# A change to a kernel

A Trainium2 kernel in raw Bass. Each change is traced through the code before it is run; then its result is given, and at the end why.

## The inputs

From the reference program:

~~~python
D_MODEL = 2048
BATCH = 1
SEQ = 256
DEPTH = 1
HEAD_DIM = 128
GRID_W = 64
Q_BLOCK = 128
EPS = 1e-6
A_HEADS = D_MODEL // (2 * HEAD_DIM)
A_KV_HEADS = A_HEADS // 4
A_GROUP = A_HEADS // A_KV_HEADS
A_ROPE_THETA = 10000.0
AXIAL_DIM = HEAD_DIM // 2
B_VDIM = 2 * HEAD_DIM
B_HEADS = D_MODEL // (2 * B_VDIM)
PARTIAL_ROPE_DIM = HEAD_DIM // 4
PARTIAL_ROPE_THETA = 500000.0
A_Q = A_HEADS * HEAD_DIM
A_KV = A_KV_HEADS * HEAD_DIM
B_QK = B_HEADS * 2 * HEAD_DIM
B_V = B_HEADS * B_VDIM
D_IN = A_Q + 2 * A_KV + 2 * B_QK + B_V
D_MIX = A_Q + B_V
D_FF = 5632
DEPTH_2 = 2
CTX_LEN = 256
POOL_WIDTH = D_MODEL // 4
CONV_WIDTH = D_MODEL // 4
NA_WIDTH = D_MODEL - POOL_WIDTH - CONV_WIDTH
MIX_WIDTH = POOL_WIDTH + NA_WIDTH + CONV_WIDTH
POOL_WINDOWS = (2, 4, 8, 16)
POOL_GROUP = POOL_WIDTH // len(POOL_WINDOWS)
NA_HEAD_DIM = 64
NA_HEADS = NA_WIDTH // NA_HEAD_DIM
NA_KH = 8
NA_KW = 16
ROPE_THETA = 10000.0
CONV_K = 31
NORM_EPS = 1e-6
LN_EPS = 1e-5
OFF_A_V = 0
def setup_inputs(seed=0):
    out = dict(first_inputs(seed))
    for name, value in second_inputs(seed + 1).items():
        if name != "x":
            out[name + "_2"] = value
    return out
def setup_inputs(seed=0):
    import zlib
    import numpy as np
    out = dict(_drawn_inputs(seed))
    spreads = {}
    factors = {'ffn1_norm': 5.081,
     'mix_norm': 3.025,
     'a_q_norm': 8.0,
     'a_k_norm': 8.0,
     'b_q_norm': 4.934,
     'b_k_norm': 4.578,
     'b_subln': 5.887,
     'ffn2_norm': 8.0,
     'out_norm': 2.875,
     'ctx_2': 2.794,
     'b_mod_2': 8.0,
     'norm_g_2': 8.0,
     'pool_scale_2': 4.243,
     'na_rpb_2': 24.703,
     'conv_dw_b_2': 57.762,
     'conv_ln_g_2': 42.021,
     'conv_ln_b_2': 64.0,
     'conv_pw_b_2': 60.247,
     'final_norm_g_2': 21.201}
    for name, (base, spread) in spreads.items():
        noise = np.random.default_rng([zlib.crc32(name.encode()), seed]).standard_normal(out[name].shape)
        drawn = base * np.exp(spread * noise) if base else spread * noise
        out[name] = __import__('jax').numpy.asarray(drawn.astype(out[name].dtype))
    for name, factor in factors.items():
        out[name] = (out[name] * factor).astype(out[name].dtype)
    return out
~~~

## The kernel

This version passes the check below. Parts that the changes do not touch are left out, as marked.

~~~python
from contextlib import ExitStack
import numpy as np
import concourse.bass as bass
from concourse import mybir
F32 = mybir.dt.float32
F32R = mybir.dt.float32r
ACT = mybir.ActivationFunctionType
ALU = mybir.AluOpType
AX = mybir.AxisListType.X
P = 128
D = 2048
KT = D // P
L = 256
CH = 512
# ... lines 15 to 19 left out
A_HEADS, B_HEADS = 8, 4
# ... lines 21 to 23 left out
GRID = 64
NB = 192
# ... lines 26 to 32 left out
LOOK = 2
RING = 4
# ... lines 35 to 63 left out
def bias_rows(rpb):
# ... lines 65 to 69 left out
    first = np.clip(q_col - 8, 0, GRID - 16)
# ... lines 71 to 77 left out
        self.pieces, self.taken, self.groups, self.fulls, self.turns = pieces, taken, groups, fulls, turns
def build(nc, a, out, xs_dram, gate_rows):
    ctx = ExitStack()
    with ctx:
        sem_names = """raw0 raw1 raw2 raw3 hi_made lo_made pieces_used acc_done acc_taken tp_done tg_full tg_hi
# ... lines 83 to 89 left out
        S = {n: ctx.enter_context(nc.semaphore(n)) for n in sem_names}
        base = (nc.sbuf_base + 63) // 64 * 64
        top = [base]
        def at(name, offset, shape, dt=F32):
            top[0] = max(top[0], base + offset + 4 * int(np.prod(shape[1:])))
            return nc.alloc_sbuf_tensor_at(name, shape, dt, offset=base + offset)
        K1 = 1024
# ... lines 97 to 99 left out
        H = 32 * K1
        Q = 96 * K1
# ... lines 102 to 137 left out
        qkvg = at("qkvg", Q, [P, 4, 4, 2 * CH])
# ... lines 139 to 148 left out
        ya = at("ya", Q + 83 * K1, [P, 4, CH])
        gC = at("gC", Q + 91 * K1, [P, 4, CH])
        rot = at("rot", Q + 99 * K1, [P, 2, 2, L])
# ... lines 152 to 158 stand in the diff
        sT = at("sT", Q + 64 * K1, [P, 4, CH])
        cpw = at("cpw", Q + 73 * K1, [P, 4, CH])
        cpb = at("cpb", Q + 99 * K1, [P, CH])
        ball = at("ball", H + 39 * K1, [P, NA_H * 6 * GRID + L])
# ... lines 163 to 169 left out
        ident = keep("ident", [P, P])
# ... lines 171 to 190 left out
        mx = keep("mx", [P, 2, 2])
# ... lines 192 to 203 left out
        acc = [ctx.enter_context(nc.psum_tensor(f"acc{i}", [P, CH], F32)) for i in range(4)]
        tp = [ctx.enter_context(nc.psum_tensor(f"tp{i}", [P, CH], F32)) for i in range(2)]
        cgw = ctx.enter_context(nc.psum_tensor("cgw", [P, 2, CH], F32))
        cg = [cgw[:, i, :] for i in range(2)]
        phases = {}
        total = [0, 0, 0, 0, 0]
        def phase(name, pieces, taken, groups, fulls=0, turns=None):
# ... lines 211 to 231 left out
        for ly in range(2):
# ... lines 233 to 244 left out
        TG = ((1, 0, 0, 0), (1, 1, 2, 1), (0, 0, 8, 0), (2, 0, 4, 1), (2, 1, 6, 0), (3, 0, 18, 1), (3, 1, 20, 0),
# ... lines 246 to 277 left out
            m, q = divmod(g, 4)
            return 2 * m + q % 2, q // 2
        def kt_of(n):
# ... lines 281 to 287 stand in the diff
            return acc[e] if g % 2 == 0 else cg[e]
        def side_bank(ly, t):
            return (cg[0], cg[1], tp[0], tp[1])[t] if ly == 0 else tp[t]
# ... lines 291 to 296 left out
        def piece_of(ly, first, t):
            return first + (2 if ly else 1) * t
# ... lines 299 to 304 left out
        O_TURNED = (0, 1, 2, 3, 12, 13, 14, 15)
# ... lines 306 to 318 left out
        def first_bank(nt, c):
            return 2 * (c % 2) if nt == 2 else 0
# ... lines 321 to 325 left out
        def raw_piece(g):
            u, half = spot(g)
            return raw[:, u % RING, half * CH:(half + 1) * CH]
        def hi_piece(act, g):
            u, half = spot(g)
# ... lines 331 to 345 left out
        def chunk_pieces(pe, src, nt, p0, kts, bank, free, after=None, before=None, apart=False, between=None):
# ... lines 347 to 351 left out
            def low_product(j, t):
                last = mm_low(pe, bank[t][:], src(0, kt_of(j), t), (p0 + j) % RING, j == kts - 1)
                if j == kts - 1 and t < nt - 1:
                    last.then_inc(S["acc_done"], 1)
                if t == nt - 1:
                    last.then_inc(S["pieces_used"], 1)
# ... lines 358 to 390 left out
        def bank_done(eng, ph, nt, c, t, kts=16):
            if t < nt - 1:
                eng.wait_ge(S["acc_done"], ph.done + (nt - 1) * c + t + 1)
            else:
                eng.wait_ge(S["pieces_used"], ph.pieces + kts * (c + 1))
# ... lines 396 to 409 left out
        def pair_cols(lap, u, off, width):
            first = lap * P + (u * P + off)
            return slice(first, first + width)
        def na_groups(step, nt):
            for g in range(1, 8 * len(kinds_of(nt)) // 2 + 1):
                step(g)
# ... lines 416 to 430 left out
        def o_total(n):
            return B_HEADS + 8 * (3 if n > 0 else 0) + 8 * (2 if n > 1 else 0)
# ... lines 433 to 518 left out
        def _(act):
# ... lines 520 to 594 left out
            def stream(p0, chunks, kts=16, last=False, after=None):
                for c in range(chunks):
                    for j in range(LOOK, kts + (0 if last and c == chunks - 1 else LOOK)):
                        hi_piece(act, p0 + kts * c + j)
                        if after:
                            after(c, j)
# ... lines 601 to 792 left out
            units = 0
            for ly in range(2):
                nt = NT[ly]
                z_side = (ca0_side, ca1_side)[ly]
                def ca_side(c, j, ly=ly, nt=nt, z_side=z_side):
                    z_side(c, j)
                    ph = phases[f"ca{ly}"]
                    if c in (2, 4) and 5 <= j < 5 + nt:
# ... lines 801 to 804 left out
                        else:
                            act.activation(ca[:, 4, t], ca[:, 4, t], ACT.Silu).then_inc(S["ag_made"], 1)
# ... lines 807 to 814 left out
                    if (c, j) in pool_places(ly)[1]:
                        g = pool_places(ly)[1].index((c, j))
                        act.wait_ge(S["pl_done"], 4 * ly + g + 1)
                        act.activation(pdT[:, g, 0:nt * P], cg[g % 2][:, 0:nt * P], ACT.Copy).then_inc(S["pl_taken"], 1)
# ... lines 819 to 821 left out
                def gate_c(c, j, ly=ly, nt=nt):
                    if c == 0 and 5 <= j < 5 + nt:
                        act.wait_ge(S["acc_taken"], phases[f"ca{ly}"].taken + 5 * nt)
                        act.activation(gC[:, j - 5], ca[:, 2, j - 5], ACT.Silu).then_inc(S["gc_made"], 1)
# ... lines 826 to 831 left out
                def conv_silu(t, ly=ly, k0=k0):
                    act.wait_ge(S["cz_done"], k0 + t + 1)
                    for c in range(4):
                        ins = act.activation(sT[:, t, c * P:(c + 1) * P], side_bank(ly, t)[:, c * P:(c + 1) * P], ACT.Silu,
# ... lines 836 to 845 stand in the diff
                        turn_columns(2 * (p - 4))
                        turn_columns(2 * (p - 4) + 1)
                    if p == 15:
# ... lines 849 to 863 stand in the diff
                    if kinds[u % U][1] < 2:
                        act.activation(pr[:, s, 0:NK], pr[:, s, 0:NK], ACT.Exp, bias=nm4[:, s, 0:1], scale=-1.0,
                                       accum_out=sm4[:, s, 0:1]).then_inc(S["p_made"], 1)
# ... lines 867 to 872 left out
                def na_pt(u):
                    act.wait_ge(S["pt_done"], u0 + u + 1)
                    act.wait_ge(S["o_done"], 12 + v0 + max(u // 2 - 1, 0))
                    w = NK if kinds[u % U][1] < 2 else 2 * L
                    act.activation(pt[:, u % 4, 0:w], tp[u % 2][:, 0:w], ACT.Copy).then_inc(S["pt_taken"], 1)
                def step(g):
# ... lines 879 to 885 left out
                G = U // 2
# ... lines 887 to 892 left out
                def o_hi(n, ly=ly, nt=nt):
                    ph, dst = phases[f"mx{ly}"], hT[0][:, kt_of(n), 0:nt * P]
                    if n in O_TURNED:
                        k = O_TURNED.index(n)
                        act.wait_ge(S["tp_done"], ph.turns + k + 1)
                        act.activation(dst, o_bank(nt, k), ACT.Copy).then_inc(S["tg_hi"], 1)
                    else:
                        act.wait_ge(S["o_taken"], o_total(ly + 1))
# ... lines 901 to 936 left out
        def _(dve):
# ... lines 938 to 940 left out
            def group_lo(g, dst, dst_hi, src):
                dve.wait_ge(S["tg_hi"], g + 1)
                dve.tensor_tensor(dst, src, dst_hi, ALU.subtract).then_inc(S["tg_lo"], 1)
# ... lines 944 to 952 left out
            def x_lo(ph, v, c):
                for f in range(2):
                    dve.wait_ge(S["tg_hi"], ph.groups + 2 * c + f + 1)
# ... lines 956 to 960 left out
                    ins.then_inc(S["tg_lo"], 1)
# ... lines 962 to 983 left out
            def z_full(ph, src, n, streams):
                f0 = ph.fulls + later(streams)
                wait(dve, "tg_lo", ph.groups - ph.fulls + f0 + n - 1)
# ... lines 987 to 989 left out
            def z_lo(ph, n, streams):
                kt = kt_of(n)
                dve.wait_ge(S["tg_hi"], ph.groups + later(streams) + n + 1)
# ... lines 993 to 997 left out
                ins.then_inc(S["tg_lo"], 1)
# ... lines 999 to 1009 left out
            def gate_up(ph, gates, ly, extra):
# ... lines 1011 to 1014 left out
                for c in range(FC):
# ... lines 1016 to 1023 left out
                    for t in range(2):
                        dve.wait_ge(S["gate_act"], gates + 2 * c + t + 1)
# ... lines 1026 to 1034 left out
            def down_proj(ph, ly, after, apart=False):
                for c in range(4):
# ... lines 1037 to 1042 left out
                    for t in range(1 if apart and c == 3 else 0, 2):
                        down_take(ph, c, t)
            def both_chunks(ph, take, after):
                for p in range(LOOK, 32 + LOOK):
                    lo_piece(dve, ph.pieces + p)
                    c = 0 if p < 16 + LOOK else 1
                    after(c, p - 16 * c)
                    if p == 30:
                        dve.wait_ge(S["acc_done"], ph.done + 1)
                        take(0, 0)
                        dve.wait_ge(S["pieces_used"], ph.pieces + 28)
                        take(0, 1)
                dve.wait_ge(S["acc_done"], ph.done + 2)
# ... lines 1056 to 1062 stand in the diff
                        if extra:
# ... lines 1064 to 1070 stand in the diff
            dve.memset(dw[:], 0.0).then_inc(S["cols_taken"], 1)
            dve.wait_ge(S["cols_taken"], 2)
            dve.wait_ge(S["cols_made"], 1)
            dve.tensor_copy(vec[:], acc[0][:, 0:NV]).then_inc(S["cols_taken"], 1)
            for j in range(LOOK):
# ... lines 1076 to 1078 left out
            def rows_take():
                dve.wait_ge(S["cols_made"], 2)
                for dst, c0, c1 in ((bmod[:], 0, 96), (cvec[:], 96, 120), (dw[:, 0, 0:124], P, P + 124),
                                    (dw[:, 1, 0:124], 2 * P, 2 * P + 124)):
                    dve.tensor_copy(dst, tp[0][:, c0:c1]).then_inc(S["cols_taken"], 1)
# ... lines 1084 to 1198 left out
                dve.tensor_copy(ob[:, h], tp[1][:].rearrange("p (t n) -> p t n", n=L)).then_inc(S["o_taken"], 1)
# ... lines 1200 to 1289 left out
                dve.tensor_tensor(xv, acc[2 * (c % 2) + t][:], xv, ALU.add).then_inc(S["acc_taken"], 1)
# ... lines 1291 to 1377 left out
                    dve.tensor_tensor(xv, tm3[:], xv, ALU.add).then_inc(S["acc_taken"], 1)
# ... lines 1379 to 1392 left out
            units = 0
            for ly in range(2):
                nt = NT[ly]
                def ca_take(i, t, ly=ly, nt=nt):
                    if i == 0 and t == 0:
                        dve.wait_ge(S["xs_out"], XS_OUT[ly])
                    dve.tensor_copy(ca[:, CA[i][1], t], acc[first_bank(nt, i) + t][:]).then_inc(S["acc_taken"], 1)
                z_side = (ca0_side, ca1_side)[ly]
                def ca_side(c, j, ly=ly, nt=nt, z_side=z_side):
# ... lines 1402 to 1410 left out
                    if c == 4 and j in ((9, 10, 14, 15) if ly == 0 else (14, 15)):
# ... lines 1412 to 1417 left out
                        dve.tensor_tensor(ya[:, t], ya[:, t], ca[:, 4, t], ALU.mult).then_inc(S["py_taken"], 1)
# ... lines 1419 to 1423 left out
                def rope(c, j, ly=ly):
# ... lines 1425 to 1451 left out
                def conv_gate(t, ly=ly, nt=nt):
# ... lines 1453 to 1456 left out
                    if t:
                        dve.wait_ge(S["yc_made"], (4 if ly else 0) + t)
# ... lines 1459 to 1466 left out
                    ins.then_inc(S["yc_made"], 1)
                def conv_end(c, j, ly=ly, nt=nt):
# ... lines 1469 to 1481 left out
                for nm_, c0, n_, snt in SEGS[ly]:
# ... lines 1483 to 1489 left out
                    def take4(i, t, c0=c0, nm_=nm_, snt=snt):
                        if nm_ == "q":
                            dve.tensor_scalar(qk2[:, 0, 4 * i + t, 0:nt * P], turned_bank(ly, nm_, t), NA_D ** -0.5, None,
                                              ALU.mult).then_inc(S["acc_taken"], 1)
                        elif nm_ == "k":
                            dve.tensor_copy(qk2[:, 1, 4 * i + t], turned_bank(ly, nm_, t)).then_inc(S["acc_taken"], 1)
                        else:
# ... lines 1497 to 1503 stand in the diff
                G = U // 2
                def na_max(u):
                    s = u % 4
                    e, t = kinds[u % U]
                    dve.wait_ge(S["s_done"], 16 + u0 + u + 1)
                    if u == 0:
                        dve.wait_ge(S["nil_made"], ly + 1)
                    if u % (2 * U) == 0:
                        dve.wait_ge(S[f"bias_in{u // U // 2}"], 16 * (ly + 1))
                    if t < 2:
                        first = (2 * (2 * (u // U) + e) + t) * NB
                        w = ball[:, first:first + NB]
                        both = bass.AP(tensor=w.tensor, offset=w.offset, ap=[w.ap[0], [2 * NA_H * NB - first, 2], [1, NB]])
                        dve.tensor_tensor_reduce(pr[:, s, 0:NK].rearrange("p (s n) -> p s n", n=NB),
                                                 score_bank(u // 2, e)[:, 0:NK].rearrange("p (s n) -> p s n", n=NB), both, -1.0, 3e38,
                                                 ALU.add, ALU.min, nm4[:, s, 0:1]).then_inc(S["m_ready"], 1)
                    else:
                        for k in range(2):
                            cols = slice(k * L, (k + 1) * L)
                            ins = dve.tensor_tensor_reduce(pr[:, s, cols], score_bank(u // 2, e)[:, cols], nil, -1.0, 3e38, ALU.add, ALU.min,
                                                           nm4[:, s, k:k + 1])
                        ins.then_inc(S["m_ready"], 1)
                def na_gate(g):
# ... lines 1527 to 1533 stand in the diff
                    for k in range(n):
                        gv = qkvg[:, 3, t + k, g // G * P:(g // G + 1) * P].rearrange("p (e d) -> p e d", d=NA_D)
                        ins = dve.tensor_tensor(gv, gv, rr4[:, s:s + 2, k:k + 1].broadcast_to([P, 2, NA_D]), ALU.mult)
                    ins.then_inc(S["gr_made"], 1)
                def na_out(g):
                    t = kinds[2 * g % U][1]
                    n = 2 if t == 2 else 1
                    cols = slice(g % 2 * L, g % 2 * L + n * P)
                    block = qkvg[:, 3, t:t + n, g // G * P:(g // G + 1) * P]
                    dve.wait_ge(S["gt_done"], v0 + g + 1)
                    dve.tensor_copy(block, tok_tiles(acc[3][:, cols])).then_inc(S["gt_taken"], 1)
                    dve.wait_ge(S["o_done"], 12 + v0 + g + 1)
                    dve.wait_ge(S["gt_taken"], v0 + g + 1)
# ... lines 1547 to 1562 stand in the diff
                    if n in O_TURNED:
                        dve.tensor_tensor(low, o_bank(nt, O_TURNED.index(n)), high.bitcast(F32),
                                          ALU.subtract).then_inc(S["tg_lo"], 1)
# ... lines 1566 to 1573 stand in the diff
                        if i == 0:
                            dve.wait_ge(S["x4r_in"], 32 if ly == 0 else 48)
                        dve.wait_ge(S[f"gat_in{i}"], 16 * (ly + 1))
                    dve.wait_ge(S["acc_taken"], phases[f"o2{ly}"].taken + t - 1 + nt * i)
                    dve.tensor_tensor(tm2[:, t % 2], acc[first_bank(nt, i) + t][:], gatb[:, t // 2, cols], ALU.mult)\
# ... lines 1579 to 1586 left out
                        dve.tensor_tensor(xv, tm2[:, t % 2], xv, ALU.add).then_inc(S["acc_taken"], 1)
# ... lines 1588 to 1626 left out
        def _(pe):
# ... lines 1628 to 1644 left out
            def begin(ph):
                pe.wait_ge(S["tg_lo"], ph.groups)
                wait(pe, "acc_taken", ph.taken)
            def x_turn(ph, c, ready=None):
                if ready:
                    ready()
                for f in range(2):
                    wait(pe, "tg_lo", ph.groups + 2 * c + f - 1 if c else ph.groups)
# ... lines 1653 to 1656 left out
                    ins.then_inc(S["tp_done"], 1)
            def h_ready(nph, kt):
                pe.wait_ge(S["tg_lo"], nph.groups + kt // 2 + 1)
            def gate_up(ph, nph, gates, turn):
                def u_turn(c):
                    pe.wait_ge(S["acc_taken"], ph.taken + 2 * c + 2)
                    pe.wait_ge(S["cols_taken"], 7)
                    for f in range(2):
                        pe.wait_ge(S["tg_lo"], ph.groups + 2 * c + f - 1)
# ... lines 1666 to 1669 left out
                        ins.then_inc(S["tp_done"], 1)
                for c in range(FC):
                    p0 = ph.pieces + 32 * c
                    for j in range(32):
                        kt, half = spot(j)
# ... lines 1675 to 1677 left out
                        for t in range(2):
                            if kt == 0 and c == 0:
                                wait(pe, "acc_taken", ph.taken - 3 + 2 * half + t)
                            elif kt == 0 and half == 0:
                                pe.wait_ge(S["gate_act"], gates + 2 * (c - 1) + t + 1)
# ... lines 1683 to 1686 left out
                            if kt == KT - 1:
                                pe.wait_ge(S["lo_made"], p0 + j + 1)
                                last = mm_low(pe, acc[2 * half + t][:], h1[0][:, kt, t * P:(t + 1) * P],
                                              (p0 + j) % RING, True)
                                if t == 0:
                                    last.then_inc(S["acc_done"], 1)
                        if kt < KT - 1:
                            pe.wait_ge(S["lo_made"], p0 + j + 1)
                            for t in range(2):
                                last = mm_low(pe, acc[2 * half + t][:], h1[0][:, kt, t * P:(t + 1) * P],
                                              (p0 + j) % RING, False)
                        last.then_inc(S["pieces_used"], 1)
# ... lines 1699 to 1703 left out
            def down_proj(ph, gates, u_turn, after, apart=False):
                def last_rows(j):
                    pe.wait_ge(S["tg_lo"], ph.groups - (2 if kt_of(j) < FT - 4 else 0))
# ... lines 1707 to 1710 left out
                for c in range(4):
                    def free(t, c=c):
                        if c == 0:
                            pe.wait_ge(S["gate_act"], gates + 2 * FC)
# ... lines 1715 to 1719 left out
            def turned_stream(ph, ly, nm_, chunks, w, free):
                for c in range(chunks):
# ... lines 1722 to 1729 left out
                    def low_product(j, b):
                        last = pe.matmul(turned_bank(ly, nm_, b), lo[:, (p0 + j) % RING, b * P:(b + 1) * P],
                                         hT[0][:, kt_of(j), 0:w], start=False, stop=j == 15)
                        if j == 15 and b < 3:
                            last.then_inc(S["acc_done"], 1)
                        if b == 3:
                            last.then_inc(S["pieces_used"], 1)
# ... lines 1737 to 1748 left out
                                low_product(j, b)
            def pair_stream(ph, src, chunks, after):
                for c in range(chunks):
# ... lines 1752 to 1763 stand in the diff
                        wait(pe, "acc_taken", ph.taken + 2 * (c - 2) + t + 1)
                    def used(h, kt, t, c=c):
                        if c == 0 and ready and (h, t) == (0, 0):
                            ready(kt)
                        return src(h, kt, t)
                    chunk_pieces(pe, used, 2, ph.pieces + 16 * c, 16, acc[2 * (c % 2):2 * (c % 2) + 2], free,
                                 lambda j, c=c: after(c, j))
            def h1_tile(h, kt, t):
                return h1[h][:, kt, t * P:(t + 1) * P]
            def hT_tile(h, kt, t):
# ... lines 1774 to 1777 left out
            pe.transpose(acc[0][:, 0:NV], vrow[:], ident[0:NV, 0:NV]).then_inc(S["cols_made"], 1)
# ... lines 1779 to 1783 left out
            def rows_turn():
                pe.wait_ge(S["tg_lo"], phases["n1"].groups + 7)
# ... lines 1786 to 1803 left out
            def heads_turn(g):
                pos, half, _, bank = TG[g]
# ... lines 1806 to 1828 left out
            def turn_p(k, pv):
                pe.wait_ge(S["pn_made"], k + 1)
                if k == 0:
                    pe.wait_ge(S["tg_lo"], g0)
# ... lines 1833 to 1845 left out
            def diff_values(h):
                pe.wait_ge(S["cg_taken"], 9 + h)
                pe.wait_ge(S["acc_taken"], phases["i1"].taken + (16 if h < 2 else 18))
                if h:
                    pe.wait_ge(S["o_taken"], h)
# ... lines 1851 to 1889 left out
            for c, kt0, n in O_PARTS:
# ... lines 1891 to 1894 left out
                for k in range(n):
# ... lines 1896 to 1904 left out
                    for t in range(2):
                        last = mm_low(pe, acc[2 * (c % 2) + t][:], oT_hi[:, kt, t * P:(t + 1) * P], (ph.pieces + i) % RING,
# ... lines 1907 to 1940 left out
            def z_stream(ph, nph, nt, after):
                for p in range(32 if nt == 2 else 0):
                    c, j = shared(p)
                    kt = kt_of(j)
                    if c == 0:
                        pe.wait_ge(S["tg_lo"], nph.groups + j + 1)
# ... lines 1947 to 1953 left out
                    for t in range(2):
                        last = mm_low(pe, acc[2 * c + t][:], hT_tile(0, kt, t), (ph.pieces + p) % RING, j == KT - 1)
                        if j == KT - 1 and t == 0:
                            last.then_inc(S["acc_done"], 1)
                    last.then_inc(S["pieces_used"], 1)
                    after(*divmod(p, 16))
                for c in range(2 if nt == 2 else 0, 5):
# ... lines 1961 to 1964 left out
                    chunk_pieces(pe, hT_tile, nt, ph.pieces + 16 * c, 16, acc[b:b + nt], free, lambda j, c=c: after(c, j),
                                 (lambda j: pe.wait_ge(S["tg_lo"], nph.groups + j + 1)) if c == 0 else None)
            units = 0
            for ly in range(2):
                nt = NT[ly]
                def ca_side(c, j, ly=ly, nt=nt):
# ... lines 1971 to 1982 left out
                    if (c, j) in pool_places(ly)[0]:
                        g = pool_places(ly)[0].index((c, j))
                        if g == 0:
                            pe.wait_ge(S["ca_const_in"], 48 * (ly + 1))
                            pe.wait_ge(S["acc_taken"], phases[f"ca{ly}"].taken + 3 * nt)
                            pe.wait_ge(S["tg_lo"], phases[f"ca{ly}"].groups)
# ... lines 1989 to 2006 left out
                pe.wait_ge(S["tg_lo"], phases[f"ca{ly}"].groups)
# ... lines 2008 to 2028 left out
                def g_side(p, ly=ly, nt=nt):
                    for t in range(nt):
                        if p == 6 + t // 2:
# ... lines 2032 to 2038 stand in the diff
                    side = g_side if nm_ == "g" else lambda p: None
                    if nm_ in "qk":
                        free = (-3, -2, -1, 0) if ly == 0 else (-2, -2, -1, 0) if nm_ == "q" else (-1, 0, 0, 0)
                        turned_stream(phases[f"s{ly}{nm_}"], ly, nm_, n_, nt * P if nm_ == "q" else 2 * L, free)
# ... lines 2043 to 2049 stand in the diff
                G = U // 2
                pe.wait_ge(S["acc_taken"], phases[f"mx{ly}"].taken - 2)
                def na_scores(g):
                    pair, t = g // G, kinds[2 * g % U][1]
                    if g % G == 0:
                        pe.wait_ge(S["st_dve"], 8 * ly + pair + 1)
                    pe.wait_ge(S["m_ready"], 16 + u0 + 2 * max(g - 1, 0))
                    q, kk = qk2[:, 0, pair], qk2[:, 1, pair]
                    for e, half in ((0, 0), (1, 1), (0, 1), (1, 0)) if t < 2 else ():
                        r, q0, k0 = slice(e * NA_D, (e + 1) * NA_D), t * P + half * 64, FIRST_KEY[2 * t + half]
                        pe.matmul(score_bank(g, e)[half * 64:half * 64 + 64, 0:P], q[r, q0:q0 + 64], kk[r, k0:k0 + P], start=True,
# ... lines 2061 to 2072 left out
                def na_turn(u):
                    pe.wait_ge(S["p_made"], 16 + u0 + u + 1)
                    pe.wait_ge(S["pt_taken"], max(u0 + u - 1, 0))
                    for j in range(3 if kinds[u % U][1] < 2 else 4):
                        src = pr[:, u % 4, j * P:(j + 1) * P] if kinds[u % U][1] < 2 else \
                            pr[:, u % 4, (j % 2) * L + j // 2 * P:(j % 2) * L + j // 2 * P + P]
                        ins = pe.transpose(tp[u % 2][:, j * P:(j + 1) * P], src, ident[:])
                    ins.then_inc(S["pt_done"], 1)
# ... lines 2081 to 2087 stand in the diff
                    ins.then_inc(S["gt_done"], 1)
                def na_values(g):
                    t, c0 = kinds[2 * g % U][1], g % 2 * L
                    w, local = (P, 1) if t < 2 else (L, 0)
                    pe.wait_ge(S["pt_taken"], u0 + 2 * g + 2)
                    cols = [pair_cols(0, g // G, e * NA_D, NA_D) for e in range(2)]
                    for j in range(2):
                        for e in range(2):
                            ins = pe.matmul(acc[2][e * NA_D:(e + 1) * NA_D, c0:c0 + w], qkvg[:, 2, 2 + j, cols[e]],
                                            pt[:, (2 * g + e) % 4, (j + local) * w:(j + local + 1) * w], start=(j == 0),
# ... lines 2098 to 2100 left out
                    for half in range(2 * local):
                        for e in range(2):
                            ins = pe.matmul(acc[2][e * NA_D:(e + 1) * NA_D, c0 + half * 64:c0 + half * 64 + 64],
                                            v_window(2 * t + half, cols[e]),
                                            pt[:, (2 * g + e) % 4, half * 64:half * 64 + 64], start=False, stop=(half == 1))
                    ins.then_inc(S["o_done"], 1)
                def step(g):
                    p = g // G
                    if g + 1 < 8 * G:
                        na_scores(g + 1)
# ... lines 2111 to 2118 stand in the diff
                pe.wait_ge(S["acc_taken"], phases[f"mx{ly}"].taken)
# ... lines 2120 to 2139 stand in the diff
                        o_turn(j + ring)
                    if ly == 0 and c and j in (8, 10):
                        t0 = j - 8
                        pe.wait_ge(S["acc_taken"], phases["o20"].taken + 4 * (c - 1) + t0 + 2)
                        z_turn(x4, t0, (c - 1) * CH)
# ... lines 2145 to 2151 stand in the diff
                        elif c > 1:
                            pe.wait_ge(S["acc_taken"], ph.taken + nt * (c - 2) + t + 1)
                    def x_ready(t):
# ... lines 2155 to 2157 left out
                    b = first_bank(nt, c)
                    chunk_pieces(pe, hT_tile, nt, ph.pieces + 16 * c, 16, acc[b:b + nt], free, lambda j, c=c: o2_side(c, j),
                                 (lambda j, ly=ly: pe.wait_ge(S["tg_lo"], phases[f"mx{ly}"].groups + j + 1))
# ... lines 2161 to 2165 left out
        def _(pool):
# ... lines 2167 to 2169 left out
            def ctx_load(c):
                if c == 0:
                    pool.wait_ge(S["tg_lo"], phases["d2"].groups)
# ... lines 2173 to 2185 left out
            for k, nm_ in enumerate(("a_q_norm", "a_k_norm", "b_q_norm", "b_k_norm")):
                pool.dma_start(gbc[:, k], row_bc(a[nm_], P)).then_inc(S["rope_in"], 16)
            for k, nm_ in enumerate(("b_lambda_q1", "b_lambda_k1", "b_lambda_q2", "b_lambda_k2")):
                pool.dma_start(lamv[:, k], row_bc(a[nm_], P)).then_inc(S["rope_in"], 16)
            pool.dma_start(sub_bc[:], row_bc(a["b_subln"], L)).then_inc(S["rope_in"], 16)
            pool.wait_ge(S["o_done"], 8 + B_HEADS)
# ... lines 2192 to 2201 left out
            for ly in range(2):
# ... lines 2203 to 2221 left out
                for h in range(2):
                    pool.dma_start(vw2[h][0:32, :], qkvg[96:P, 2, 0, h * CH:(h + 1) * CH]).then_inc(S["vw_in"], 16)
                    pool.dma_start(vw2[h][32:P, :], qkvg[0:96, 2, 1, h * CH:(h + 1) * CH]).then_inc(S["vw_in"], 16)
# ... lines 2225 to 2229 left out
                pool.wait_ge(S["yc_made"], (4 if ly else 0) + nt)
                pool.dma_start(vw1[0:96, :], qkvg[32:P, 2, 0, :]).then_inc(S["vw_in"], 16)
                pool.dma_start(vw1[96:P, :], qkvg[0:32, 2, 1, :]).then_inc(S["vw_in"], 16)
                pool.wait_ge(S["pieces_used"], phases[f"mx{ly}"].pieces)
# ... lines 2234 to 2237 left out
                pool.wait_ge(S["tg_lo"], phases[f"mx{ly}"].groups + 12)
# ... lines 2239 to 2247 left out
            pool.wait_ge(S["tg_lo"], phases["o21"].groups)
# ... lines 2249 to 2251 left out
def kernel(**inputs):
# ... lines 2253 to 2262 left out
    arrays.update(cosa=cosa, sina=sina, cosb=cosb, sinb=sinb, cosn=cosn, sinn=sinn, pmat=pool_matrices(),
                  ident=np.eye(P, dtype=np.float32))
# ... lines 2265 to 2268 left out
    gates = nc.dram_tensor("gate_rows", (2, 2, D), F32, kind="Internal").ap()
# ... lines 2270 to 2273 left out
~~~

## The check

Each version is built for the chip and then run in the instruction-level simulator with its race detector on. The run must end, and the outputs must be finite and agree with the reference within bounds. A version can fail by a data race, a semaphore race, a deadlock, NaN or inf, wrong values, a read of memory that it has not written, or a refusal by the build. The simulator fills memory that was never written with NaN and refuses most reads of bytes that still belong to an earlier tile. The race detector takes semaphore waits and drains, with what follows from them, as order. Queue order serves between TensorE's matmuls and transposes, except in the row-tile case below; on another engine it does not order a compute instruction's write after an earlier compute instruction's read, whatever the distance. It also counts as data races, when nothing orders them, two engines on one PSUM bank and 32-partition quadrant, reads included; two matmuls from different row tiles of one tiling mode into one bank and quadrant; and two Pool instructions in which different Q7 cores both read or both write the same 16 partitions, the cores being counted from each operand's start partition. A wait on an engine's compute instruction covers its earlier compute instructions. Most reads of SBUF or PSUM bytes last written under another tensor's name are refused, padding included.

## Change 1, to the kernel above

~~~diff
--- before.py
+++ after.py
@@ -152,7 +152,7 @@
         vw1 = at("vw1", Q + 99 * K1, [P, 2 * CH])
         vw2 = [at("vw2a", Q + 103 * K1, [P, CH]), at("vw2b", Q + 81 * K1, [P, CH])]
         pr = at("pr", H + 8 * K1, [P, 4, CH])
-        pt = at("pt", H + 31 * K1, [P, 4, CH])
+        pt = at("pt", H + 16 * K1, [P, 4, CH])
         ropn = at("ropn", Q + 81 * K1, [P, 2, L])
         rn = at("rn", Q + 101 * K1, [P, 2, 2, P])
         zb = qkvg[:, 3, :, CH:2 * CH]
@@ -281,7 +281,7 @@
             u, half = spot(n)
             return 2 * u + half
         def o_bank(nt, k):
-            return tp[k % 2][:] if nt == 4 else (tp[0], tp[1], acc[2], acc[3])[k % 4][:, 0:L]
+            return (cg[0], cg[1], tp[0][:], tp[1][:])[k % 4][:, 0:nt * P]
         def turned_bank(ly, nm_, b):
             return acc[(b + 2) % 4][:, 0:L] if ly and nm_ == "q" else acc[b][:]
         def score_bank(g, e):
@@ -836,10 +836,16 @@
                                              scale=cvec[:, 8 + 4 * ly + c:9 + 4 * ly + c],
                                              bias=cvec[:, 16 + 4 * ly + c:17 + 4 * ly + c])
                     ins.then_inc(S["s_made"], 1)
-                def gates(c, nt=nt, ly=ly):
-                    act.wait_ge(S["acc_taken"], phases[f"s{ly}g"].taken + nt * (c + 1))
-                    half = qkvg[:, 3, 0:nt, c * CH:(c + 1) * CH]
+                def gates(nt=nt, ly=ly):
+                    act.wait_ge(S["acc_taken"], phases[f"s{ly}g"].taken + nt)
+                    half = qkvg[:, 3, 0:nt, 0:CH]
                     act.activation(half, half, ACT.Silu).then_inc(S["gates_made"], 1)
+                def last_gates(t, nt=nt, ly=ly):
+                    bank_done(act, phases[f"s{ly}g"], nt, 1, t)
+                    if t == 0:
+                        act.wait_ge(S["yc_made"], (4 if ly else 0) + nt - 1)
+                    act.activation(qkvg[:, 3, t, CH:2 * CH], acc[first_bank(nt, 1) + t][:], ACT.Silu)\
+                       .then_inc(S["acc_taken"], 1)
                 def g_side(c, j, ly=ly, nt=nt):
                     p = 16 * c + j
                     if p in (4, 5):
@@ -849,15 +855,17 @@
                         act.wait_ge(S["z_made"], (5 if ly else 0) + 1)
                         act.activation(sv[:, 0:nt], sv[:, 0:nt], ACT.Sqrt).then_inc(S["cf_sd"], 1)
                     if p == 22:
-                        gates(0)
+                        gates()
                     for t in range(nt):
                         if p == piece_of(ly, 24, t):
                             conv_silu(t)
+                        if p == 31 and t < nt - 1:
+                            last_gates(t)
                 for k, (nm_, _, n_, _) in enumerate(SEGS[ly]):
                     stream(phases[f"s{ly}{nm_}"].pieces, n_, after=gate_c if k == 0 else g_side if k == 3 else None)
                 U = 6 if nt == 4 else 4
                 u0, v0, kinds = units, units // 2, kinds_of(nt)
-                gates(1)
+                last_gates(nt - 1)
                 def na_exp(u):
                     s = u % 4
                     act.wait_ge(S["m_ready"], 16 + u0 + u + 1)
@@ -1056,7 +1064,7 @@
                 take(1, 0)
                 dve.wait_ge(S["pieces_used"], ph.pieces + 32)
                 take(1, 1)
-            def stream(ph, chunks, nt, evac, last=False, extra=None, after=None, first=0):
+            def stream(ph, chunks, nt, evac, last=False, extra=None, after=None, first=0, by_scalar=False):
                 for c in range(first, chunks):
                     for j in range(LOOK, 16 + (0 if last and c == chunks - 1 else LOOK)):
                         lo_piece(dve, ph.pieces + 16 * c + j)
@@ -1064,7 +1072,7 @@
                             extra(c, j - LOOK)
                         if after:
                             after(c, j)
-                    for t in range(nt):
+                    for t in range(0 if by_scalar and c == chunks - 1 else nt):
                         bank_done(dve, ph, nt, c, t)
                         evac(c, t)
             dve.memset(ones[:], 1.0).then_inc(S["cols_taken"], 1)
@@ -1497,7 +1505,7 @@
                             bank = acc[first_bank(snt, i) + t]
                             dve.tensor_copy(qkvg[:, c0 // 2, t, bass.ds(i * CH, CH)], bank[:]).then_inc(S["acc_taken"], 1)
                     stream(phases[f"s{ly}{nm_}"], n_, snt, take4, extra=tap,
-                           after=rope if nm_ == "v" else conv_end if nm_ == "g" else None)
+                           after=rope if nm_ == "v" else conv_end if nm_ == "g" else None, by_scalar=nm_ == "g")
                 U = 6 if nt == 4 else 4
                 u0, v0, kinds = units, units // 2, kinds_of(nt)
                 dve.wait_ge(S["acc_taken"], phases[f"mx{ly}"].taken)
@@ -1527,7 +1535,7 @@
                     s, t = 2 * g % 4, kinds[2 * g % U][1]
                     n = 2 if t == 2 else 1
                     if g == 0:
-                        dve.wait_ge(S["gates_made"], 2 * (ly + 1))
+                        dve.wait_ge(S["gates_made"], ly + 1)
                     dve.wait_ge(S["p_made"], 16 + u0 + 2 * g + 2)
                     wait(dve, "gr_made", v0 + g - 1)
                     link(dve.reciprocal(rr4[:, s:s + 2, 0:n], sm4[:, s:s + 2, 0:n]))
@@ -1547,16 +1555,16 @@
                     dve.tensor_tensor(block, tok_tiles(acc[2][:, cols]), block, ALU.mult).then_inc(S["o_taken"], 1)
                 def step(g):
                     p = g // G
-                    na_gate(g - 1)
+                    if g < 8 * G:
+                        na_gate(g - 1)
                     for u in (2 * g + 2, 2 * g + 3):
                         if g + 1 < 8 * G:
                             na_max(u)
+                    if g == 8 * G - 1:
+                        na_gate(g)
+                    if g == 8 * G:
+                        o_low(0)
                     na_out(g - 1)
-                dve.wait_ge(S["yc_made"], (4 if ly else 0) + nt)
-                for u in range(4):
-                    na_max(u)
-                na_groups(step, nt)
-                units += 8 * U
                 def o_low(n, ly=ly, nt=nt):
                     dve.wait_ge(S["tg_hi"], phases[f"mx{ly}"].groups + n + 1)
                     high, low = (h[:, kt_of(n), 0:nt * P] for h in hT)
@@ -1566,8 +1574,12 @@
                     else:
                         dve.tensor_tensor(tok_tiles(low), head_rows(nt, n), tok_tiles(high.bitcast(F32)),
                                           ALU.subtract).then_inc(S["tg_lo"], 1)
-                for n in range(LOOK):
-                    o_low(n)
+                dve.wait_ge(S["yc_made"], (4 if ly else 0) + nt)
+                for u in range(4):
+                    na_max(u)
+                na_groups(step, nt)
+                units += 8 * U
+                o_low(1)
                 def add_gated(i, t, ly=ly, nt=nt):
                     cols = bass.ds(i * CH, CH)
                     if t == 0:
@@ -1752,12 +1764,13 @@
                     b = first_bank(2, c)
                     chunk_pieces(pe, src, 2, ph.pieces + 16 * c, 16, acc[b:b + 2],
                                  lambda t, c=c: pe.wait_ge(S["acc_taken"], ph.taken + 2 * (c - 2) + t + 1),
-                                 lambda j, c=c: after(16 * c + j))
-            def stream(ph, src, chunks, nt, before, after=lambda p: None):
+                                 lambda j, c=c: after(16 * c + j), apart=c == chunks - 1)
+            def stream(ph, src, chunks, nt, before, after=lambda p: None, apart=False):
                 for c in range(chunks):
                     chunk_pieces(pe, src, nt, ph.pieces + 16 * c, 16, acc,
                                  lambda t, c=c: wait(pe, "acc_taken", ph.taken + nt * (c - 1) + t + 1 if c else
-                                                     ph.taken + min(t + 1 - before, 0)), lambda j, c=c: after(16 * c + j))
+                                                     ph.taken + min(t + 1 - before, 0)), lambda j, c=c: after(16 * c + j),
+                                 apart=apart and c == chunks - 1)
             def stream2(ph, src, chunks, after, ready=None):
                 for c in range(chunks):
                     def free(t, c=c):
@@ -2032,7 +2045,7 @@
                             cv_turn(t)
                         if p == piece_of(ly, 20, t):
                             normed_turn(t)
-                        if p == piece_of(ly, 25, t):
+                        if p == min(piece_of(ly, 25, t), 27):
                             pointwise(t)
                 before = nt
                 for nm_, _, n_, snt in SEGS[ly]:
@@ -2043,7 +2056,7 @@
                     elif snt == 2:
                         pair_stream(phases[f"s{ly}{nm_}"], hT_tile, n_, side)
                     else:
-                        stream(phases[f"s{ly}{nm_}"], hT_tile, n_, snt, before, side)
+                        stream(phases[f"s{ly}{nm_}"], hT_tile, n_, snt, before, side, nm_ == "g")
                     before = snt
                 U = 6 if nt == 4 else 4
                 u0, v0, kinds = units, units // 2, kinds_of(nt)
@@ -2081,7 +2094,7 @@
                 def na_gate(g):
                     t, c0 = kinds[2 * g % U][1], g % 2 * L
                     pe.wait_ge(S["gr_made"], v0 + g + 1)
-                    pe.wait_ge(S["o_taken"], B_HEADS + v0 + max(g - 1, 0))
+                    pe.wait_ge(S["o_taken"], B_HEADS + v0 + (g if g == 8 * G - 1 else max(g - 1, 0)))
                     for k in range(2 if t == 2 else 1):
                         ins = pe.transpose(acc[3][:, c0 + k * P:c0 + (k + 1) * P],
                                            qkvg[:, 3, t + k, g // G * P:(g // G + 1) * P], ident[:])
@@ -2111,8 +2124,25 @@
                     for u in (2 * g, 2 * g + 1):
                         if g < 8 * G:
                             na_turn(u)
+                    if g == 8 * G:
+                        o_turn(0)
+                        o_turn(1)
                     na_gate(g - 1)
                     na_values(g - 1)
+                ring = 4
+                def o_turn(n, ly=ly, nt=nt, ring=ring):
+                    ph, kt, k = phases[f"mx{ly}"], kt_of(n), O_TURNED.index(n)
+                    if k >= ring:
+                        pe.wait_ge(S["tg_lo"], ph.groups + O_TURNED[k - ring] + 1)
+                    if k == 0:
+                        pe.wait_ge(S["m_ready"], 16 + units)
+                    if k in (2, 3):
+                        pe.wait_ge(S["pt_taken"], units + k - 3)
+                    for t in range(nt):
+                        src = ya[:, t, kt * P:(kt + 1) * P] if kt < 4 else gC[:, t, (kt - 12) * P:(kt - 11) * P]
+                        ins = pe.transpose(o_bank(nt, k)[:, t * P:(t + 1) * P], src, ident[:])
+                    ins.then_inc(S["tp_done"], 1)
+                units += 8 * U
                 na_scores(0)
                 pe.wait_ge(S["yc_made"], (4 if ly else 0) + nt)
                 na_scores(1)
@@ -2120,20 +2150,7 @@
                 na_turn(0)
                 na_turn(1)
                 na_groups(step, nt)
-                units += 8 * U
-                pe.wait_ge(S["pt_taken"], units)
-                ring = 8 // nt
-                def o_turn(n, ly=ly, nt=nt, ring=ring):
-                    ph, kt, k = phases[f"mx{ly}"], kt_of(n), O_TURNED.index(n)
-                    if k >= ring:
-                        pe.wait_ge(S["tg_lo"], ph.groups + O_TURNED[k - ring] + 1)
-                    if k in (2, 3):
-                        pe.wait_ge(S["o_taken"], o_total(ly + 1))
-                    for t in range(nt):
-                        src = ya[:, t, kt * P:(kt + 1) * P] if kt < 4 else gC[:, t, (kt - 12) * P:(kt - 11) * P]
-                        ins = pe.transpose(o_bank(nt, k)[:, t * P:(t + 1) * P], src, ident[:])
-                    ins.then_inc(S["tp_done"], 1)
-                for n in range(ring):
+                for n in range(2, ring):
                     o_turn(n)
                 def o2_side(c, j, ly=ly, nt=nt, ring=ring, o_turn=o_turn):
                     if c == 0 and j + ring in O_TURNED:
@@ -2145,7 +2162,9 @@
                 ph = phases[f"o2{ly}"]
                 for c in range(4):
                     def free(t, c=c, ph=ph, nt=nt, ly=ly):
-                        if c == 0:
+                        if c == 0 and t < 2:
+                            pe.wait_ge(S["m_ready"], 16 + units)
+                        elif c == 0 or (nt == 2 and c == 1):
                             pe.wait_ge(S["o_taken"], o_total(ly + 1))
                         elif nt == 4:
                             pe.wait_ge(S["acc_taken"], ph.taken + nt * (c - 1) + t + 1)
~~~

### Trace

1. The diff in order.
- `pt` moves from `H + 31 * K1` to `H + 16 * K1` (8 KiB).
- `o_bank` becomes cg0, cg1, tp0, tp1 by `k % 4`, for both layers.
- ACT: `gates` handles chunk 0 only. `last_gates(t)` reads the acc banks of the second g chunk, writes `qkvg[:, 3, t, CH:2 * CH]` and increments `acc_taken`.
- DVE: `stream` gains `by_scalar`, and the last g chunk is no longer evacuated there.
- DVE `na_gate`: the `gates_made` threshold becomes `ly + 1`. `step` is reordered at the end, and `o_low` is defined earlier, with `o_low(0)` inside the last step.
- PE: `apart` on the last chunk of `pair_stream` and of the g `stream`; `pointwise` at `min(..., 27)`.
- PE `na_gate`: a stricter `o_taken` for the last group. `o_turn(0)` and `o_turn(1)` run in the last step; ring is 4; the `m_ready` wait is new, and the `pt_taken` wait moves into `o_turn` for k = 2 and 3.
- PE o2 `free`: acc0 and acc1 wait on `m_ready`, the others on `o_taken`.

2. `pt` space. `pr` is 4*512*4 = 8 KiB at H+8K..16K. `ball` is (16*6*64+256)*4 = 25600 B at H+39K..64K, taking `NA_H` as 16 (1024/64). New `pt` is H+16K..24K, so it meets neither. If `hT` fills H..H+64K at 2 KiB per kt, which its declaration would settle, `pt` lies on hT[0] kt 8..11 and no longer on hT[1] kt 0..3. ACT writes `pt` after `pt_done`, which PE gives after the g stream's matmuls; the Trainium skill says matmuls start and complete in program order. `o_hi` for n = 4..11 waits `o_total`, hence after every `na_values`. Other tensors in H+16K..24K are declared on lines left out; nothing printed collides.

3. Names and indices. `na_groups` runs g = 1..8G (24 for U = 6, 16 for U = 4). `step` names `o_low` and `o_turn`, both defined before `na_groups(step, nt)` is called. PE's `units += 8 * U` also precedes it, and `o_turn` reads `units` at call time, so for layer 0 it sees 48. `u0` and `v0` were captured earlier. Closed.

4. Does the early `o_turn(0)` overwrite cg0 too soon? The last group 8G-1 is odd, so its scores are in cg. `pe.wait_ge(S["m_ready"], 16 + units)` is met only when all 8U `na_max` have finished. cg1 is covered by the same wait. k = 2 waits `pt_taken` for units-1, which is u = 16G-2, the last reader of tp0; k = 3 waits for units, the last reader of tp1. For k >= 4 the wait is `tg_lo` past `O_TURNED[k - 4]`, and `o_low` itself waits for `o_hi`, so both readers are done. `j + ring` gives j = 8..11 for n = 12..15. `ya` and `gC` are ready through `yc_made`, waited before `na_scores(1)`.

5. Does `o_low(0)` in the last step deadlock? It needs `o_hi(0)`, which needs `tp_done` from `o_turn(0)`. PE issues `o_turn(0)` at step 8G, ahead of `na_gate(8G-1)`. ACT's last `na_pt` needs `o_done` only up to group 8G-3, finished a step earlier. None of these needs `na_out(8G-1)`. ACT's lines between are left out but unchanged.
The writes to hT[1] could fall on `ball`, which DVE read in `na_max`. Queue order would not serve there, but the chain `m_ready`, `o_turn`, `tp_done`, `o_hi`, `tg_hi` does. The last `na_values` still reads `pt`, now clear of hT[1] kt 0..3. Closed.

6. The reordered last gate. At g = 8G-1 DVE does `na_gate(8G-2)`, `na_gate(8G-1)`, `na_out(8G-2)`. Formerly `gr_made` for a group implied the previous `na_out`; for the last it no longer does, so PE's transpose into acc3 could meet DVE's reads of acc3 for 8G-2. PE now waits `o_taken` at B_HEADS + v0 + 8G-1, which is `na_out(8G-2)`. acc2's write follows in PE order. The wait is reachable: `na_values(8G-2)` was issued in PE step 8G-1, and DVE's extra gate needs only `p_made`, which comes from scores already taken. `rr4` slots repeat every second group, and `wait(dve, "gr_made", v0 + g - 1)` covers that. The two groups' `qkvg` blocks differ in t.

7. `last_gates` and semaphores. In layer 0, at p = 31 (c = 1, j = 15) ACT has already made hi piece 31, then waits `acc_done` for banks 0..2. PE needs lo piece 31 from DVE, and DVE needs no later hi piece for it. Bank 3 waits `pieces_used` at pieces+32. `acc_taken` now has increments from DVE (chunk 0) and ACT (chunk 1). PE's chunk 1 writes wait for chunk 0's counts, so ACT's increments follow DVE's. The next DVE increments come after `acc_taken` has reached the mx phase's count. No threshold can be met by a mixture.

8. acc readers. PE's first scores wait `mx.taken - 2`: with nt = 4 that frees acc0 and acc1; with nt = 2 all of chunk 0 (acc0, acc1) is taken. acc2 and acc3 wait through `gr_made`, behind DVE's wait for all takes. DVE's second-half gates are covered by that same `acc_taken` wait, the first half by `gates_made` at `ly + 1`. The ScalarE read of fp32 PSUM to SBUF is legal.

9. `zb` is `qkvg[:, 3, :, CH:2 * CH]`, the bytes that `last_gates` writes. Can conv work still be reading them? ACT waits `yc_made` at nt-1, so `conv_gate(0)` to `conv_gate(nt-2)` are finished; the last row waits the whole stream. Is `conv_gate(nt-1)` ordered before `last_gates(nt-1)`? Its body and place are left out. The printed `if t:` wait lets DVE see only the first nt-1 gates before the removed copies wrote the same bytes, which is the same strength as the new ACT wait. A left-out DVE-only wait would be a gap, but none is shown.

10. Could the `yc_made` wait at p = 31 hang? DVE's lo piece 32 needs ACT's hi piece 32, issued after `last_gates`. So `conv_gate(nt-2)` must come before DVE's lo piece 32. `pointwise(2)` for layer 0 is at PE p = 27, which leaves room, and demanding only nt-1 fits a last gate placed later. The exact place is left out.

11. `apart`. `pointwise(3)` moves from 28 to 27, so no side work falls on j = 12..15 of the last chunk. ACT's `conv_silu(3)` is at p = 27, after hi piece 27, and does not wait on PE's p = 28. Layer 1 has 25 and 27. The low products still give `acc_done` and `pieces_used`. The body of `chunk_pieces` is left out, but the parameter exists.

12. o2 `free`. acc0 and acc1 were last read by the last even group's `na_max`, covered by `m_ready`. acc2 and acc3 wait `o_taken`: t = 2, 3 of c = 0 for nt = 4, and c = 1 for nt = 2 (`first_bank` gives 2). Later chunks keep `acc_taken`. All the `tg_lo` of the turned tiles are waited in c = 0, before later uses of tp and cg.

13. Weighing. No printed line yields a fault. Riskiest is ACT's write of `qkvg`'s second half over `zb`, closed as far as shown by the `yc_made` wait and `bank_done`; next the early `o_turn(0)` into cg0, closed by `m_ready` at `16 + units`. The residual risk is an unordered last `conv_gate`, or a tensor unseen at H+16K. The forecast is a pass.

Verdict before the run: it passes the check (chance of passing: 77 in 100).

### Result

The version passed the check.

## Why change 1 passed

A near version failed with a data race:

~~~text
PsumBankConflict: PSUM bank conflict (core 0): PE WRITE(acc3) and the earlier DVE READ(acc3) both use PSUM bank 3, partitions 0-31, and nothing orders them: the earlier instruction is DVE instruction #3209 and engine PE is only synchronized with DVE instructions through #3208.
Prior Instruction I-13962 : DVE TensorCopy wait:S[gt_done]>=23 out=[dt.float32@qkvg_94_set+14208:[[16384, 128], [1, 128]]] in=[dt.float32@acc3_set:[[512, 128], [1, 128]]]  update:S[gt_taken]++1
[cut]
~~~

From that version to this one:

~~~diff
--- before.py
+++ after.py
@@ -2095,5 +2095,5 @@
                     t, c0 = kinds[2 * g % U][1], g % 2 * L
                     pe.wait_ge(S["gr_made"], v0 + g + 1)
-                    pe.wait_ge(S["o_taken"], B_HEADS + v0 + max(g - 1, 0))
+                    pe.wait_ge(S["o_taken"], B_HEADS + v0 + (g if g == 8 * G - 1 else max(g - 1, 0)))
                     for k in range(2 if t == 2 else 1):
                         ins = pe.transpose(acc[3][:, c0 + k * P:c0 + (k + 1) * P],
~~~

The easiest place to break was acc3 at the end of the mixer. In the last DVE steps `na_gate(g)` for the final group now runs before `na_out(g - 1)`. In layer 0 (U = 6, G = 3, 8G = 24) that puts `na_gate(23)` ahead of `na_out(22)`. PE's `gr_made` wait for group 23 therefore no longer covers the copy of group 22 out of acc3. In the old order it did, because `na_out(22)` preceded `na_gate(23)` on DVE.

The line that keeps it right is `(g if g == 8 * G - 1 else max(g - 1, 0))`. With B_HEADS = 4 and v0 = 0, PE now waits for `o_taken` 27, which `na_out(22)` supplies; the near version waited for 26, which `na_out(21)` supplies.

Its message fits. The earlier reader waits `S[gt_done]>=23` and updates `gt_taken`, so it is the `dve.tensor_copy(block, tok_tiles(acc[3][:, cols]))` of group 22. PE's write is likely group 23's transpose, synchronized only through #3208, the instruction before the copy. Groups alternate column halves, but both lie in bank 3.

The rule, two engines on one PSUM bank and quadrant with nothing ordering them, is the check's and is named in the message. The Trainium skill's PSUM page says hardware raises an error for such overlap, disjoint columns included. The chip was not run.

The trace in hindsight. No conclusion proved false here, but one reason in step 7 holds only for layer 0: in layer 1 the g stream runs through `pair_stream`, whose chunk 1 wait is `ph.taken + 2 * (c - 2) + t + 1`, so PE does not wait there for chunk 0's counts. What puts ACT's increments after DVE's in layer 1 is ACT's own `gates()` at p = 22, which waits for `acc_taken` at the phase's start plus nt before `last_gates` at p = 31. Step 6 decided the case: it saw that `gr_made` for the last group "no longer does" imply the previous `na_out`, and closed it with the `o_taken` wait at B_HEADS + v0 + 8G-1. The near version fails on exactly that pair. Step 13 ranked the `zb` overwrite as riskiest; the near run shows acc3 was at least as exposed, though step 6 had closed it.

Steps 2, 9, 10 and 11 rested partly on left-out lines: what else lies at H+16K, the body and place of `conv_gate`, and `chunk_pieces`. The pass settles for the simulator that no race, hang or stale read arises there.

To carry over. When one engine's steps are reordered so that a producer's signal comes before an earlier read of the same PSUM bank, recount what each wait on that signal still implies. Here the old `gr_made` wait silently covered the acc3 copy, and only a raised `o_taken` threshold replaced it.
